# A change to a kernel

A Trainium2 kernel in raw Bass. Each change is traced through the code before it is run; then its result is given, and at the end why.

## The inputs

From the reference program:

~~~python
D_MODEL = 1024
BATCH = 1
SEQ = 256
DEPTH = 2
N_A_LAYERS = DEPTH // 2
N_B_LAYERS = DEPTH - N_A_LAYERS
D_FF = 2816
CHUNK = 128
GMLP_HALF = 2 * D_MODEL
GMLP_GROUPS = 16
GMLP_GROUP_DIM = GMLP_HALF // GMLP_GROUPS
N_HEADS = 8
QK_NOPE = 128
QK_ROPE = 64
V_DIM = 128
KV_RANK = 256
Q_RANK = 512
Q_BLOCK = 128
ROPE_THETA = 10000.0
RMS_EPS = 1e-6
LN_EPS = 1e-5
NEG_INF = -1e30
DEPTH_2 = 1
RET_HEADS = 4
RET_DK = 64
RET_DV = 128
RET_QK = RET_HEADS * RET_DK
RET_V = RET_HEADS * RET_DV
FOX_HEADS = 8
FOX_DH = 64
FOX_W = FOX_HEADS * FOX_DH
D_FF_2 = -(-8 * D_MODEL // (3 * 256)) * 256
ROPE_BASE = 10000.0
EPS = 1e-6
IN_SIZES = (RET_QK, RET_QK, RET_V, RET_V, FOX_W, FOX_W, FOX_W, FOX_HEADS, D_MODEL, D_MODEL)
IN_COLS = sum(IN_SIZES)
_drawn_inputs = setup_inputs
def setup_inputs(seed=0):
    out = dict(first_inputs(seed))
    for name, value in second_inputs(seed + 1).items():
        if name != "x":
            out[name + "_2"] = value
    return out
def setup_inputs(seed=0):
    import zlib
    import numpy as np
    out = dict(_drawn_inputs(seed))
    spreads = {}
    factors = {'ffn_post_g': 3.545,
     'mix_pre_g': 2.775,
     'gmlp_ln_g': 6.568,
     'gmlp_ln_b': 6.641,
     'gmlp_b_s': 4.179,
     'kv_norm_g': 4.416,
     'kv_a_norm_g': 4.601,
     'mla_q_norm_g': 8.0,
     'g_mix_2': 6.411,
     'g_ret_norm_2': 8.0,
     'g_fox_q_2': 8.0,
     'g_fox_k_2': 8.0,
     'g_ffn_2': 7.154}
    for name, (base, spread) in spreads.items():
        noise = np.random.default_rng([zlib.crc32(name.encode()), seed]).standard_normal(out[name].shape)
        drawn = base * np.exp(spread * noise) if base else spread * noise
        out[name] = __import__('jax').numpy.asarray(drawn.astype(out[name].dtype))
    for name, factor in factors.items():
        out[name] = (out[name] * factor).astype(out[name].dtype)
    return out
~~~

## The kernel

This version passes the check below. Parts that the changes do not touch are left out, as marked.

~~~python
from contextlib import ExitStack
import math
import numpy as np
import concourse.bass as bass
from concourse import mybir
ALU = mybir.AluOpType
ACT = mybir.ActivationFunctionType
AX_X = mybir.AxisListType.X
F32 = mybir.dt.float32
F32R = mybir.dt.float32r
I32 = mybir.dt.int32
P = 128
BANK = 512
SLOTS = 6
# ... lines 15 to 47 left out
def build(nc, a, out):
    S, D = a["x"].shape[1:]
    TT = S // P
# ... lines 51 to 69 left out
    Z_QR, Z_KR, Z_VR, Z_GT, Z_QF, Z_KF, Z_VF, Z_F, Z_AR, Z_AF = 0, 256, 512, 1024, 1536, 2048, 2560, 3072, 3080, 4104
# ... lines 71 to 73 left out
    with ctx:
# ... lines 75 to 77 left out
        def sem(name):
            if name not in sems:
                sems[name] = ctx.enter_context(nc.semaphore(name))
            return sems[name]
# ... lines 82 to 90 left out
        gpost = sb("gpost", [P, 2, D])
# ... lines 92 to 139 left out
        gfox = gpost
# ... lines 141 to 213 left out
        slot_used = [sem(f"slot_used{i}") for i in range(SLOTS)]
# ... lines 215 to 220 left out
        RET_O = [4, 5, 0, 1]
        FOX_O = [2, 3, 4, 5]
# ... lines 223 to 226 left out
        def _(sp):
            use = [0] * SLOTS
            def take(s):
                use[s] += 1
                return use[s] - 1
# ... lines 232 to 238 left out
            def gate_up(s, n, gate, up, col):
                load(s, n, (pair(s)[:, :, 0:FT], gate[:, 2 * s:2 * s + 2, bass.ds(col, FT)]),
                     (pair(s)[:, :, FT:2 * FT], up[:, 2 * s:2 * s + 2, bass.ds(col, FT)]))
            def rows(s, n, w, c):
                wc = w[:, bass.ds(c, 1), :].rearrange("p c n -> p (c n)")
                load(s, n, (raw[:, s, 0:512], wc[:, 0:512]), (raw[:, s, 512:1024], wc[:, 512:1024]))
            def chunked(w):
                return w.rearrange("(c p) n -> p c n", p=P)
            def ffn_first(w_gate, w_up):
                gate, up = chunked(w_gate), chunked(w_up)
                for s in range(4):
                    gate_up(s, take(s), gate, up, 0)
            def ffn_rest(w_gate, w_up, w_down, between=()):
                gate, up, down = chunked(w_gate), chunked(w_up), chunked(w_down)
                for f in range(2):
                    rows(4 + f, take(4 + f), down, f)
                base = [n - 1 for n in use]
                parts = len(between) + 1
                for part in range(parts):
                    with sp.Fori(1 + part * (NF - 1) // parts, 1 + (part + 1) * (NF - 1) // parts) as j:
                        for s in range(4):
                            gate_up(s, j + base[s], gate, up, j * FT)
                        for f in range(2):
                            rows(4 + f, j + base[4 + f], down, j * 2 + f)
# ... lines 263 to 279 left out
            def all_rows(slots, w):
                for c, s in enumerate(slots):
                    rows(s, take(s), w, c)
# ... lines 283 to 294 left out
            def load_post(g):
# ... lines 296 to 298 left out
                sp.dma_start(gpost[:, k % 2, :], g.partition_broadcast(P)).then_inc(sem(f"gpost_in{k % 2}"), 16)
# ... lines 300 to 305 left out
            def load_constants():
                sp.dma_start(mask[:], a["c_mask"]).then_inc(sem("mask_in"), 16)
                sp.dma_start(cos2[:], a["c_cos"].rearrange("(t p) d -> p t d", p=P)).then_inc(sem("rope2_in"), 16)
                sp.dma_start(sin2[:], a["c_sin"].rearrange("(t p) d -> p t d", p=P)).then_inc(sem("rope2_in"), 16)
                sp.dma_start(bfor[:], a["b_forget_2"][0].partition_broadcast(P)).then_inc(sem("bfor_in"), 16)
            def load_ln(dst, src, half):
                cut = slice(half * HALF // 2, (half + 1) * HALF // 2)
                sp.dma_start(dst[:, cut], src[0, cut].partition_broadcast(P)).then_inc(sem("ln_in"), 16)
            ffn_rest(a["ffn_w_gate"][0, 0], a["ffn_w_up"][0, 0], a["ffn_w_down"][0, 0],
                     (lambda: load_ln(ln_g, a["gmlp_ln_g"], 0), lambda: load_post(a["ffn_post_g"][0, 0]),
                      lambda: load_ln(ln_g, a["gmlp_ln_g"], 1), lambda: load_ws(0), lambda: load_ws(1)))
            w_in = chunked(a["gmlp_w_in"][0])
            wide(w_in, HALF, 2)
            load_ln(ln_b, a["gmlp_ln_b"], 0)
            wide(w_in, HALF + UNIT, 2)
            load_ln(ln_b, a["gmlp_ln_b"], 1)
            wide(w_in, 0, 2)
            load_post(a["mix_post_g"][0])
            wide(w_in, UNIT, 2)
            load_constants()
            all_rows(W_OUT, chunked(a["gmlp_w_out"][0]))
            ffn(a["ffn_w_gate"][0, 1], a["ffn_w_up"][0, 1], a["ffn_w_down"][0, 1],
                (lambda: load_post(a["ffn_post_g"][0, 1]), lambda: load_post(a["ffn_post_g"][1, 0])))
            dkv = chunked(a["w_dkv"])
            for c, s in enumerate(DKV):
                load(s, take(s), (pair(s)[:, 0, 0:R_KV + ROPE], dkv[:, 2 * c, :]),
                     (pair(s)[:, 1, 0:R_KV + ROPE], dkv[:, 2 * c + 1, :]))
            ukv = chunked(a["w_ukv"])
            def ukv_unit(i):
                s = UKV[i]
                w = ukv[:, i % 2, (i // 2) * UNIT:(i // 2 + 1) * UNIT]
                load(s, take(s), (raw[:, s, 0:512], w[:, 0:512]), (raw[:, s, 512:1024], w[:, 512:1024]))
            ukv_unit(0)
            ukv_unit(1)
            ffn_first(a["ffn_w_gate"][1, 0], a["ffn_w_up"][1, 0])
            ukv_unit(2)
            ukv_unit(3)
            ffn_rest(a["ffn_w_gate"][1, 0], a["ffn_w_up"][1, 0], a["ffn_w_down"][1, 0],
                     (lambda: load_post(a["mix_post_g"][1]),))
            dq = chunked(a["mla_w_dq"][0])
            for s in DQ:
                tile512(s, take(s), dq, 0)
            uq = chunked(a["mla_w_uq"][0])
            for i, s in enumerate(UQ):
                w = uq[:, i % 4, (i // 4) * 768:(i // 4 + 1) * 768]
                load(s, take(s), (raw[:, s, 0:384], w[:, 0:384]), (raw[:, s, 384:768], w[:, 384:768]))
            all_rows(WO, chunked(a["mla_w_o"][0]))
            ffn(a["ffn_w_gate"][1, 1], a["ffn_w_up"][1, 1], a["ffn_w_down"][1, 1],
                (lambda: load_post(a["ffn_post_g"][1, 1]),))
            w_in2 = chunked(a["w_in_2"][0])
            for s in range(4):
                tile512(s, take(s), w_in2, 0)
            s = 4
            load(s, take(s), (raw[:, s, 0:32].rearrange("p (c n) -> p c n", c=4), w_in2[:, 0:4, Z_F:Z_F + 8]),
                 (raw[:, s, 32:64].rearrange("p (c n) -> p c n", c=4), w_in2[:, 4:8, Z_F:Z_F + 8]))
            wide(w_in2, BANK, 5)
            sp.wait_ge(sem("h_new"), 24)
            for qk, g in ((0, a["g_fox_q_2"]), (1, a["g_fox_k_2"])):
                for head in range(H):
                    sp.dma_start(gfox[:, 0, qk * 512 + head * 64:qk * 512 + head * 64 + 64],
                                 g[0].partition_broadcast(P)).then_inc(sem("gfox_in"), 16)
            sp.dma_start(upto, a["c_upto"]).then_inc(sem("cum_c_in"), 16)
            sp.dma_start(ones, a["c_ones"]).then_inc(sem("cum_c_in"), 16)
            wide(w_in2, Z_AR, 4)
# ... lines 370 to 378 stand in the diff
                for half in range(2):
                    sp.wait_ge(sem("h_new"), 29 + 2 * t + half)
                    cut = slice(half * BANK, (half + 1) * BANK)
                    sp.dma_start(out[0, t * P:(t + 1) * P, cut], h[:, t, cut]).then_inc(sem("out_done"), 16)
            sp.wait_ge(sem("out_done"), 16 * 2 * TT)
        @block.gpsimd
        def _(pool):
            own = [0]
            def step(ins):
                own[0] += 1
                ins.then_inc(sem("pool_own"), 1)
                pool.wait_ge(sem("pool_own"), own[0])
            step(nc.gpsimd.memset(half_neg[:], -0.5))
            for name, n, scale, eps, signals, halves in roots:
                if name == "post_ffn000":
                    pool.wait_ge(sem("ws_in"), 32)
                    nc.gpsimd.affine_select(out=ws_sb, in_=ws_sb, compare_op=ALU.is_ge, fill=0.0, base=0,
                                            pattern=[[0, GROUPS], [-1, P]], channel_multiplier=1
                                            ).then_inc(sem("ws_masked"), 1)
                pool.wait_ge(*sums(name, signals))
                total = st("s_" + name)[:, 0:n]
                if halves == 2:
                    step(nc.gpsimd.tensor_tensor(total, total, st("s_" + name)[:, 1:2], ALU.add))
                step(nc.gpsimd.tensor_scalar(total, total, scale, eps, ALU.mult, ALU.add))
                nc.gpsimd.tensor_tensor(st("r_" + name), total, half_neg[:, 0:n],
                                        ALU.pow).then_inc(sem("root_ready"), 1)
                if name == "ln":
                    pool.wait_ge(sem("ln_in"), 64)
                    for t in range(TT):
                        pool.wait_ge(sem("v_normed"), t + 1)
                        step(nc.gpsimd.tensor_tensor(v_sb[:, t, :], v_sb[:, t, :], ln_g, ALU.mult))
                        nc.gpsimd.tensor_tensor(v_sb[:, t, :], v_sb[:, t, :], ln_b, ALU.add
                                                ).then_inc(sem("v_ready"), 1)
        @block.scalar
        def _(act):
            use = [0] * SLOTS
            seen = {}
            own = [0]
            def count(name, by=1):
                seen[name] = seen.get(name, 0) + by
                return seen[name]
            def high(s, n, gain=None, width=None, each=None):
                act.wait_ge(raw_in[s], n * 32 + 32)
                if not (isinstance(n, int) and n == 0):
                    act.wait_ge(slot_used[s], n)
                if gain is not None:
                    for c in range(2):
                        cut, k = slice(c * BANK, c * BANK + (width or BANK)), gain_col[gain] + 2 * s + c
                        ins = nc.scalar.activation(whi[:, s, cut], raw[:, s, cut], ACT.Copy, scale=gcol[:, k:k + 1])
                elif each is not None:
                    ins = nc.scalar.activation(whi[:, s, 0:width], raw[:, s, 0:width], ACT.Copy, scale=gcol[:, each:each + 1])
                else:
                    ins = nc.scalar.copy(whi[:, s, 0:width or UNIT], raw[:, s, 0:width or UNIT])
                ins.then_inc(hi_done[s], 1)
            def take(s):
                use[s] += 1
                return use[s] - 1
            def highs(slots, gain=None, width=None):
                for s in slots:
                    high(s, take(s), gain, width)
            def following(gain=None, width=None):
                return lambda s: high(s, take(s), gain, width)
            def gated_tile(t, pre):
                nc.scalar.activation(hid[:, t, :], ps[:, 4 + t, 0:FT], ACT.Silu, scale=st(f"r_{pre}{t}")
# ... lines 443 to 445 left out
            def ffn_first(name, pre):
# ... lines 447 to 453 left out
                act.wait_ge(slot_used[3], use[3])
                gated_tile(1, pre)
                more(3)
            def ffn_rest(name, pre, then=None):
# ... lines 458 to 466 left out
                with act.Fori(1, NF - 1) as j:
                    for s in range(3):
                        high(s, j + base[s], name)
                    act.wait_ge(slot_used[3], j + base[3])
# ... lines 471 to 480 left out
                highs([4])
                turned_tile(0)
                highs([5])
                last = slot_used[3], use[3]
# ... lines 485 to 493 left out
            def latest(s):
                return slot_used[s], use[s]
# ... lines 496 to 547 left out
            def wide(pairs, gain, root, func, dst, then, opening, between=None, before_last=None):
                base = list(use)
                def tile(i, par, more, first=False):
# ... lines 551 to 561 left out
                    act.wait_ge(slot_used[3], i * 2 + (base[3] + par))
# ... lines 563 to 589 left out
            highs([0, 1, 2, 3], "ffn00")
# ... lines 591 to 594 left out
            highs([4, 5])
# ... lines 596 to 609 left out
            highs([4, 5])
            for r in range(GROUPS // 2):
# ... lines 612 to 614 left out
                if r >= 2 and r < 7:
                    highs(W_OUT[2 * r + 2:2 * r + 4])
            done = latest(W_OUT[-1])
            after_rows("post_mix0", "pre_ffn01", done, following("ffn01"))
            highs([4, 5])
# ... lines 620 to 623 left out
            def ukv_high(i):
                high(UKV[i], take(UKV[i]), width=UNIT, each=gain_col["kva"] + i % 2)
# ... lines 626 to 651 left out
            for half in range(2):
# ... lines 653 to 656 left out
                if half == 0:
                    highs([4, 5])
# ... lines 659 to 662 left out
            def uq_high(i):
                high(UQ[i], take(UQ[i]), width=768, each=gain_col["q"] + i % 4)
# ... lines 665 to 686 left out
            def queries_out(half):
                act.wait_ge(slot_used[UQ[4 * half + 3]], q_uses[half])
# ... lines 689 to 694 left out
                act.wait_ge(sem("qrt_full"), r + 1)
                nc.scalar.copy(qrt[:, 2 * r:2 * r + 2, :].rearrange("p c n -> p (c n)"), ps[:, 0, :]
                               ).then_inc(sem("qrt_ready"), 1)
            queries_turned(0)
            uq_high(6)
            uq_high(7)
            def exponentials(kind, scale, probs, turned_probs, sums_of, after=None):
                for i in range(H + 1):
                    if i < H:
                        act.wait_ge(sem(kind + "_max_ready"), i + 1)
                        for t in range(TT):
                            blk = probs[:, i % 3, 0:P] if t == 0 else probs[:, i % 3, P:3 * P]
                            ins = nc.scalar.activation(blk, blk, ACT.Exp, bias=st(f"{kind}_nmax{i}", TT)[:, t:t + 1],
                                                       scale=scale, accum_out=sums_of(i, t))
                        ins.then_inc(sem(kind + "_exp_done"), 1)
                    if i >= 1:
                        act.wait_ge(sem(kind + "_pt_full"), i)
                        nc.scalar.copy(turned_probs[:, (i - 1) % 2, :], ps[:, 6, 0:3 * P]
                                       ).then_inc(sem(kind + "_pt_ready"), 1)
                        if after:
                            after(i - 1)
            def outputs_high(i):
                act.wait_ge(sem("flip_full"), count("flip_full"))
                nc.scalar.copy(kthi[:, i:i + 2, :].rearrange("p c n -> p (c n)"), ps[:, 7, :]
                               ).then_inc(sem("flip_high"), 1)
            def between_heads(i):
                if i == 1:
                    queries_out(1)
                    queries_turned(1)
                if i in (2, 3, 4):
                    highs(WO[2 * i - 4:2 * i - 2])
                if i in (2, 4, 6):
                    outputs_high(i - 2)
                if i == H - 1:
                    highs(WO[6:8])
            exponentials("mla", MLA_SCALE, p_sb, pt_sb, lambda i, t: st(f"mla_sum{i % 2}", TT)[:, t:t + 1], between_heads)
            outputs_high(H - 2)
            done = latest(WO[-1])
            after_rows("post_mix1", "pre_ffn11", done, following("ffn11"))
            highs([4, 5])
            ffn_first("ffn11", "pre_ffn11")
            ffn_rest("ffn11", "pre_ffn11", following("mix2"))
            after_ffn("post_ffn11", "pre_mix2", latest(5))
            act.wait_ge(sem("f_gained"), 1)
            highs([4], width=64)
            f_done = latest(4)
            wide(3, "mix2", "pre_mix2", ACT.Copy, lambda t, c: z[:, t, bass.ds(c, BANK)], following("mix2"), True)
            act.wait_ge(*f_done)
            for t in range(TT):
                ins = nc.scalar.activation(z[:, t, Z_F:Z_F + 8], ps[:, t, 0:8], ACT.Copy, scale=st(f"r_pre_mix2{t}"))
            ins.then_inc(sem("f_ready"), 1)
            act.wait_ge(sem("logf_x"), 1)
            nc.scalar.activation(logf[:, 1, :], logf[:, 1, :], ACT.Exp, scale=-1.0).then_inc(sem("logf_e"), 1)
            act.wait_ge(sem("logf_e"), 1)
            nc.scalar.activation(logf[:, 1, :], logf[:, 1, :], ACT.Ln, bias=1.0).then_inc(sem("logf_l"), 1)
            def retention_turned():
                for r in range(2):
                    act.wait_ge(sem("rqk_full"), r + 1)
                    nc.scalar.copy(turned[:, 2 * r:2 * r + 2, :].rearrange("p c n -> p (c n)"), ps[:, 2 + r, :]
                                   ).then_inc(sem("rqk_ready"), 1)
                act.wait_ge(sem("wide_read"), 2 + 8 + 6)
                for t in range(TT):
                    ins = nc.scalar.activation(z[:, t, Z_GT:Z_GT + 512], z[:, t, Z_GT:Z_GT + 512], ACT.Silu)
# ... lines 758 to 770 stand in the diff
            exponentials("fox", 1.0, p2_sb, pt2_sb, lambda i, t: st("fox_sums", TT * H)[:, t * H + i:t * H + i + 1],
                         between_heads)
            flip_high(0, 6)
            flip_high(1, 7)
            highs(OUT2[0:4])
            count("tile0_done")
            flip_high(0, 4)
            flip_high(0, 5, 4)
            flip_high(1, 6)
            flip_high(1, 7, 4)
            highs(OUT2[4:6])
            highs(OUT2[6:8])
            after_rows(None, "pre_ffn2", None, following("ffn2"))
            highs([4, 5])
            ffn_first("ffn2", "pre_ffn2")
            ffn_rest("ffn2", "pre_ffn2")
        @block.vector
        def _(dve):
            use = [0] * SLOTS
            seen = {}
            own = [0]
            def count(name, by=1):
                seen[name] = seen.get(name, 0) + by
                return seen[name]
            def mark(ins):
                own[0] += 1
                ins.then_inc(sem("dve_own"), 1)
            def settle():
                dve.wait_ge(sem("dve_own"), own[0])
            def f32(x):
                return x.bitcast(F32)
            def low(s, n, gain=None, width=None, each=None):
                dve.wait_ge(hi_done[s], n + 1)
                if gain is not None:
                    for c in range(2):
                        cut, k = slice(c * BANK, c * BANK + (width or BANK)), gain_col[gain] + 2 * s + c
                        ins = nc.vector.scalar_tensor_tensor(out=wlo[:, s, cut], in0=raw[:, s, cut], scalar=gcol[:, k:k + 1],
                                                             in1=f32(whi[:, s, cut]), op0=ALU.mult, op1=ALU.subtract)
                elif each is not None:
                    ins = nc.vector.scalar_tensor_tensor(out=wlo[:, s, 0:width], in0=raw[:, s, 0:width],
                                                         scalar=gcol[:, each:each + 1], in1=f32(whi[:, s, 0:width]),
                                                         op0=ALU.mult, op1=ALU.subtract)
                else:
                    w = slice(0, width or UNIT)
                    ins = nc.vector.tensor_tensor(wlo[:, s, w], raw[:, s, w], f32(whi[:, s, w]), ALU.subtract)
                ins.then_inc(lo_done[s], 1)
            def take(s):
                use[s] += 1
                return use[s] - 1
            def lows(slots, gain=None, width=None):
                for s in slots:
                    low(s, take(s), gain, width)
            def following(gain=None, width=None):
                return lambda s: low(s, take(s), gain, width)
            def gated_tile(t, pre, n):
                dve.wait_ge(sem("silu_done"), n)
                nc.vector.scalar_tensor_tensor(out=hid[:, t, :], in0=ps[:, 4 + t, FT:2 * FT], scalar=st(f"r_{pre}{t}"),
                                               in1=hid[:, t, :], op0=ALU.mult, op1=ALU.mult
                                               ).then_inc(sem("hid_ready"), 1)
            def ffn_first(name, pre):
                more = following(name)
                count("tile0_done")
                gated_tile(0, pre, count("silu_done"))
                for s in range(3):
# ... lines 835 to 837 left out
            def ffn_rest(name, pre, then=None):
# ... lines 839 to 864 left out
                lows([4])
                turned_tile(0)
                lows([5])
# ... lines 868 to 877 left out
            def latest(s):
                return slot_used[s], use[s]
            def acc_gained(k, t, half):
# ... lines 881 to 883 left out
                ins = nc.vector.tensor_tensor(fg[:, t, cut], ps[:, 2 * t + half, :], gpost[:, k % 2, cut], ALU.mult)
                if half:
                    ins.then_inc(sem("acc_read"), 1)
                else:
                    mark(ins)
            def renew(name, t):
# ... lines 890 to 892 left out
                for half in range(2):
                    cut = slice(half * BANK, (half + 1) * BANK)
                    nc.vector.scalar_tensor_tensor(out=h[:, t, cut], in0=fg[:, t, cut], scalar=st(f"r_{name}{t}"),
                                                   in1=h[:, t, cut], op0=ALU.mult, op1=ALU.add).then_inc(sem("h_new"), 1)
# ... lines 897 to 952 left out
            def wide(pairs, gain, then):
# ... lines 954 to 960 left out
                for s in range(4):
                    low(s, take(s), gain)
# ... lines 963 to 966 left out
            def rotate(dst, x, cos, sin, heads, tmp):
# ... lines 968 to 972 left out
                mark(nc.vector.tensor_tensor(t0, x1, c, ALU.mult))
                mark(nc.vector.tensor_tensor(t1, x2, s, ALU.mult))
                settle()
                mark(nc.vector.tensor_tensor(dst[:, :, 0:RH], t0, t1, ALU.subtract))
                settle()
                mark(nc.vector.tensor_tensor(t0, x2, c, ALU.mult))
                mark(nc.vector.tensor_tensor(t1, x1, s, ALU.mult))
                settle()
                mark(nc.vector.tensor_tensor(dst[:, :, RH:2 * RH], t0, t1, ALU.add))
# ... lines 982 to 986 left out
            mark(nc.vector.tensor_copy(posf, pos_i[:]))
            settle()
            for t in range(TT):
                mark(nc.vector.tensor_scalar(ang[:, t, :], freq, posf[:, t:t + 1], None, ALU.mult))
            settle()
            for quarter, dst in ((0.25, turns), (0.0, red)):
                mark(nc.vector.tensor_scalar(whole, ang, 1.0 / (2.0 * math.pi), quarter, ALU.mult, ALU.add))
                settle()
                mark(nc.vector.tensor_scalar(whole, whole, ROUND, -ROUND, ALU.add, ALU.add))
                settle()
                src = ang
                for part in TWO_PI:
                    for t in range(TT):
                        mark(nc.vector.scalar_tensor_tensor(out=dst[:, t, :], in0=whole[:, t, :], scalar=-part,
                                                            in1=src[:, t, :], op0=ALU.mult, op1=ALU.add))
                    settle()
                    src = dst
                mark(nc.vector.tensor_scalar(dst, dst, quarter * 2.0 * math.pi, PI_DOWN, ALU.add, ALU.min))
# ... lines 1005 to 1008 left out
            lows([0, 1, 2, 3], "ffn00")
            flip_low(1, 6)
            flip_low(1, 7, 4)
            lows([4, 5])
# ... lines 1013 to 1020 left out
            for k in range(2 * V_TILES):
                if k + 1 < 2 * V_TILES:
                    lows([0, 1, 2, 3], "mix0")
                else:
                    lows([0, 1, 2, 3])
                if k < V_TILES:
                    dve.wait_ge(sem("wide_read"), 2 + k + 1)
                    for t in range(TT):
                        mark(nc.vector.bn_stats(st("bn", 48)[:, (4 * t + k) * 6:(4 * t + k) * 6 + 6],
                                                v_sb[:, t, k * BANK:(k + 1) * BANK]))
                if k == V_TILES - 1:
                    settle()
                    for t in range(TT):
                        mark(nc.vector.bn_aggr(st("mv", 16)[:, 2 * t:2 * t + 2], st("bn", 48)[:, 24 * t:24 * t + 24]))
# ... lines 1035 to 1037 left out
                if V_TILES <= k < V_TILES + TT:
                    t = k - V_TILES
                    nc.vector.tensor_scalar(v_sb[:, t, :], v_sb[:, t, :], mv[:, t, 0:1], st("r_ln")[:, t:t + 1],
                                            ALU.subtract, ALU.mult).then_inc(sem("v_normed"), 1)
            def mix(r):
                dve.wait_ge(sem("spatial_full"), r + 1)
                for g in (2 * r, 2 * r + 1):
                    k = gain_col["bs"] + g
                    ug = u_sb[:, :, g * GD:(g + 1) * GD]
                    ins = nc.vector.scalar_tensor_tensor(
                        out=ug, in0=ps[:, 4 + r % 2, (g % 2) * S:(g % 2) * S + S].rearrange("p (n d) -> p n d", n=TT),
                        scalar=gcol[:, k:k + 1], in1=ug, op0=ALU.add, op1=ALU.mult)
# ... lines 1050 to 1052 left out
            for r in range(GROUPS // 2):
# ... lines 1054 to 1056 left out
                if r == 0:
                    lows([4, 5])
                if r >= 2 and r < 7:
                    lows(W_OUT[2 * r + 2:2 * r + 4])
            done = latest(W_OUT[-1])
            after_rows("post_mix0", 1, done, following("ffn01"))
            lows([4, 5])
# ... lines 1064 to 1067 left out
            def ukv_low(i):
                low(UKV[i], take(UKV[i]), width=UNIT, each=gain_col["kva"] + i % 2)
# ... lines 1070 to 1073 left out
            for t in range(TT):
                ins = nc.vector.tensor_tensor_reduce(out=fg[:, t, 0:R_KV], in0=ckv[:, t, 0:R_KV], in1=ckv[:, t, 0:R_KV],
                                                     scale=1.0, scalar=0.0, op0=ALU.mult, op1=ALU.add,
# ... lines 1077 to 1085 left out
            for t in range(TT):
                ins = nc.vector.tensor_scalar(ckv[:, t, 0:R_KV], ckv[:, t, 0:R_KV], st("r_kva")[:, t:t + 1], None, ALU.mult)
# ... lines 1088 to 1099 left out
            for half in range(2):
                dve.wait_ge(*v_done[half])
                nc.vector.tensor_copy(v_mla[:, :, half * 512:(half + 1) * 512], ps[:, 6:8, :]).then_inc(sem("v_read"), 1)
                if half == 0:
                    lows([4, 5])
# ... lines 1105 to 1108 left out
            def uq_low(i):
                low(UQ[i], take(UQ[i]), width=768, each=gain_col["q"] + i % 4)
# ... lines 1111 to 1130 left out
            def softmax(kind, scale, probs, add_mask, after, normalise=True):
                def masked(i):
# ... lines 1133 to 1138 left out
                    mark(nc.vector.tensor_reduce(mx[:, 0:1], probs[:, i % 3, 0:P], AX_X, ALU.max))
                    mark(nc.vector.tensor_reduce(mx[:, 1:2], probs[:, i % 3, P:3 * P], AX_X, ALU.max))
                    settle()
                    nc.vector.tensor_scalar(st(f"{kind}_nmax{i}", TT), mx, -scale, None, ALU.mult
                                            ).then_inc(sem(kind + "_max_ready"), 1)
                def normed(i):
                    dve.wait_ge(sem(kind + "_exp_done"), i + 1)
                    rcp = st(f"{kind}_rcp{i % 2}", TT)
                    mark(nc.vector.reciprocal(rcp, st(f"{kind}_sum{i % 2}", TT)))
                    settle()
                    nc.vector.tensor_scalar(probs[:, i % 3, 0:P], probs[:, i % 3, 0:P], rcp[:, 0:1], None, ALU.mult)
                    nc.vector.tensor_scalar(probs[:, i % 3, P:3 * P], probs[:, i % 3, P:3 * P], rcp[:, 1:2], None,
                                            ALU.mult).then_inc(sem(kind + "_p_ready"), 1)
# ... lines 1152 to 1160 left out
            def between_heads(i):
# ... lines 1162 to 1165 left out
                if i in (2, 3, 4):
                    lows(WO[2 * i - 4:2 * i - 2])
                if i == H - 1:
                    lows(WO[6:8])
# ... lines 1170 to 1172 left out
            def mla_mask(i, dst):
                nc.vector.scalar_tensor_tensor(out=dst[:, 0:P], in0=ps[:, 4 + i % 2, 0:P], scalar=st("r_q0"),
                                               in1=mask[:, 0:P], op0=ALU.mult, op1=ALU.add)
                return nc.vector.scalar_tensor_tensor(out=dst[:, P:3 * P], in0=ps[:, 4 + i % 2, P:3 * P],
                                                      scalar=st("r_q1"), in1=mask[:, P:3 * P],
                                                      op0=ALU.mult, op1=ALU.add)
# ... lines 1179 to 1182 left out
            lows([4, 5])
            ffn_first("ffn11", "pre_ffn11")
            ffn_rest("ffn11", "pre_ffn11", following("mix2"))
            after_ffn("post_ffn11", 5, latest(5))
            s = 4
            dve.wait_ge(raw_in[s], 32 * use[s] + 32)
            f_raw = raw[:, s, 0:8 * KC].rearrange("p (c n) -> p c n", c=KC)
            k = gain_col["mix2"]
            nc.vector.tensor_tensor(f_raw, f_raw, gcol[:, k:k + KC].unsqueeze(2).to_broadcast([P, KC, 8]), ALU.mult
                                    ).then_inc(sem("f_gained"), 1)
            lows([4], width=64)
            count("tile0_done")
            wide(3, "mix2", following("mix2"))
            dve.wait_ge(sem("f_ready"), 1)
            dve.wait_ge(sem("bfor_in"), 16)
            for t in range(TT):
                mark(nc.vector.tensor_tensor(logf[:, 0, 8 * t:8 * t + 8], z[:, t, Z_F:Z_F + 8], bfor[:], ALU.add))
            settle()
            nc.vector.scalar_tensor_tensor(out=logf[:, 1, :], in0=logf[:, 0, :], scalar=-1.0, in1=logf[:, 0, :],
                                           op0=ALU.mult, op1=ALU.max).then_inc(sem("logf_x"), 1)
            mark(nc.vector.tensor_scalar(logf[:, 2, :], logf[:, 0, :], 0.0, None, ALU.min))
            settle()
            for k in range(3):
                lows([0, 1, 2, 3], "mix2")
                if k == 0:
                    dve.wait_ge(sem("wide_read"), 2 + 8 + 6)
                    dve.wait_ge(sem("rope2_in"), 32)
                    for t in range(TT):
                        rotate(ro_t[:, t, :].rearrange("p (h r) -> p h r", h=8),
                               z[:, t, 0:512].rearrange("p (h r) -> p h r", h=8), cos2[:, t, :], sin2[:, t, :], 8, st_sb)
                if k == 1:
                    squares = turned.rearrange("p a b -> p (a b)").rearrange("p (t n) -> p t n", t=TT)
                    mark(nc.vector.tensor_tensor(squares, z[:, :, Z_QF:Z_QF + 1024], z[:, :, Z_QF:Z_QF + 1024], ALU.mult))
                    settle()
                    for qk, name in enumerate(("foxq", "foxk")):
                        nc.vector.tensor_reduce(st("s_" + name).rearrange("p (t h) -> p t h", t=TT),
                                                squares[:, :, qk * 512:qk * 512 + 512].rearrange("p t (h r) -> p t h r", h=H),
                                                AX_X, ALU.add).then_inc(sem("sum_ready"), 1)
                    dve.wait_ge(sem("logf_l"), 1)
                    nc.vector.tensor_tensor(logf[:, 0, :], logf[:, 2, :], logf[:, 1, :], ALU.subtract
                                            ).then_inc(sem("logf_ready"), 1)
                    settle()
                    dve.wait_ge(*sums("foxk", 1))
                    nc.vector.memset(st("rotated2"), 0.0).then_inc(sem("r_rotated"), 1)
                if k == 2:
                    for qk, name in enumerate(("foxq", "foxk")):
                        dve.wait_ge(*rooted(name))
                        for t in range(TT):
                            zh = z[:, t, Z_QF + qk * 512:Z_QF + qk * 512 + 512].rearrange("p (h r) -> p h r", h=H)
                            mark(nc.vector.tensor_tensor(zh, zh, st("r_" + name)[:, 8 * t:8 * t + 8].unsqueeze(2)
                                                         .to_broadcast([P, H, 64]), ALU.mult))
            settle()
            dve.wait_ge(sem("cum_full"), 1)
            nc.vector.tensor_copy(cum.rearrange("p t h -> p (t h)"), ps[:, 2, 0:16]).then_inc(sem("cum_ready"), 1)
            dve.wait_ge(sem("cumt_full"), 1)
            nc.vector.tensor_scalar(ncumt, ps[0:8, 3, 0:S], -1.0, None, ALU.mult).then_inc(sem("ncumt_ready"), 1)
            dve.wait_ge(sem("gfox_in"), 16 * 2 * H)
            for t in range(TT):
                zz = z[:, t, Z_QF:Z_QF + 1024]
                ins = nc.vector.tensor_tensor(zz, zz, gfox[:, 0, :], ALU.mult)
            ins.then_inc(sem("fqk_normed"), 1)
            dve.wait_ge(sem("decay_in"), 16)
            for i in range(HR):
                dve.wait_ge(sem("rst_full"), i + 1)
                if i >= 2:
# ... lines 1248 to 1261 stand in the diff
                mark(nc.vector.bn_stats(st("bn", 48)[:, 6 * k:6 * k + 6], ps[:, t, i * P:(i + 1) * P]))
            settle()
            for k in range(TT * HR):
                mark(nc.vector.bn_aggr(st("mv", 16)[:, 2 * k:2 * k + 2], st("bn", 48)[:, 6 * k:6 * k + 6]))
            settle()
            nc.vector.tensor_copy(st("s_ret"), mv[:, :, 1]).then_inc(sem("sum_ready"), 1)
            for k in range(TT * HR):
                t, i = divmod(k, HR)
                mark(nc.vector.scalar_tensor_tensor(out=ro_t[:, t, i * P:(i + 1) * P], in0=ps[:, t, i * P:(i + 1) * P],
                                                    scalar=mv[:, k, 0:1], in1=z[:, t, Z_GT + i * P:Z_GT + (i + 1) * P],
                                                    op0=ALU.subtract, op1=ALU.mult))
            dve.wait_ge(*rooted("ret"))
            settle()
            for t in range(TT):
                rt = ro_t[:, t, :].rearrange("p (h n) -> p h n", h=HR)
                nc.vector.tensor_tensor(rt, rt, st("r_ret")[:, HR * t:HR * (t + 1)].unsqueeze(2).to_broadcast([P, HR, P]),
# ... lines 1278 to 1283 stand in the diff
                                               in1=mask[:, 0:P], op0=ALU.add, op1=ALU.add)
                return nc.vector.scalar_tensor_tensor(out=dst[:, P:3 * P], in0=ps[:, 4 + i % 2, P:3 * P],
                                                      scalar=cum[:, 1, i:i + 1], in1=mask[:, P:3 * P],
                                                      op0=ALU.add, op1=ALU.add)
            dve.wait_ge(sem("cum_ready"), 1)
            def fox_out(half):
                dve.wait_ge(sem("fpv_full"), half + 1)
                for t in range(TT):
                    k = t * H + half * 4
                    rcp = st("fox_rcp", TT * H)[:, k:k + 4]
                    mark(nc.vector.reciprocal(rcp, st("fox_sums", TT * H)[:, k:k + 4]))
                    settle()
                    nc.vector.tensor_tensor(
                        z[:, t, Z_QF + half * S:Z_QF + (half + 1) * S].rearrange("p (h d) -> p h d", h=4),
                        ps[:, 7, t * S:(t + 1) * S].rearrange("p (h d) -> p h d", h=4),
                        rcp.unsqueeze(2).to_broadcast([P, 4, 64]), ALU.mult).then_inc(sem("fo_ready"), 1)
            def between_heads(i):
                if i == 5:
                    fox_out(0)
                    lows(FOX_O[2:4])
                    yf_done[0] = latest(FOX_O[3])
                if i == 6:
                    dve.wait_ge(*yr_done)
                    for t in range(TT):
                        ins = nc.vector.tensor_tensor(fg[:, t, :], acc(t), z[:, t, Z_AR:Z_AR + D], ALU.mult)
                    ins.then_inc(sem("yr_read"), 1)
            softmax("fox", 1.0, p2_sb, fox_mask, between_heads, normalise=False)
            fox_out(1)
            flip_low(0, 6)
            flip_low(1, 7)
            lows(OUT2[0:2])
            for t in range(TT):
                zf = z[:, t, Z_AF:Z_AF + D]
                if t == 0:
                    tile0()
                    dve.wait_ge(sem("yr_read"), 1)
                else:
                    dve.wait_ge(*yf_done[0])
                mark(nc.vector.tensor_tensor(zf, acc(t), zf, ALU.mult))
                settle()
                nc.vector.tensor_tensor(fg[:, t, :], fg[:, t, :], zf, ALU.add).then_inc(sem("merged"), 1)
                if t == 0:
                    lows(OUT2[2:4])
                    flip_low(0, 4)
                    flip_low(0, 5, 4)
            flip_low(1, 6)
            flip_low(1, 7, 4)
            lows(OUT2[4:6])
            lows(OUT2[6:8])
            done = latest(OUT2[7])
            after_rows(None, None, done, following("ffn2"))
            lows([4, 5])
            ffn_first("ffn2", "pre_ffn2")
            ffn_rest("ffn2", "pre_ffn2")
            for t, done in enumerate(((sem("tile0_done"), count("tile0_done")), latest(5))):
                dve.wait_ge(*done)
                for half in range(2):
                    cut = slice(half * BANK, (half + 1) * BANK)
                    nc.vector.tensor_tensor(h[:, t, cut], ps[:, 2 * t + half, :], h[:, t, cut], ALU.add
                                            ).then_inc(sem("h_new"), 1)
        @block.tensor
        def _(pe):
            use = [0] * SLOTS
            seen = {}
# ... lines 1348 to 1363 left out
            def take(s):
                use[s] += 1
                return use[s] - 1
# ... lines 1367 to 1383 left out
            def tile_product(n_of, bank=4):
                for s in range(4):
# ... lines 1386 to 1391 left out
                    ins.then_inc(slot_used[s], 1)
            def opening(k, n_of, width=BANK):
                base = seen["kt_ready"] - 2
                for t in range(TT):
                    for s in range(4):
# ... lines 1397 to 1405 left out
                        if t:
                            ins.then_inc(slot_used[s], 1)
# ... lines 1408 to 1414 left out
            def row_unit(slots, c, last):
                s = slots[c]
                made(s, take(s))
                for t in range(TT):
                    ins = row_chunk(s, c, t, c == 0, last)
                ins.then_inc(slot_used[s], 1)
            def end_rows(slots, chunks, k):
                tail = range(chunks - 4, chunks)
                for t in range(TT):
                    for c in tail:
                        if t == 0:
                            made(slots[c], take(slots[c]))
# ... lines 1427 to 1429 left out
                        if t:
                            ins.then_inc(slot_used[slots[c]], 1)
# ... lines 1432 to 1437 left out
            def ffn_first(k):
                opening(k, lambda s: use[s])
                for s in range(4):
                    take(s)
            def ffn_rest():
# ... lines 1443 to 1454 left out
                def down(j, first=False):
                    pe.wait_ge(sem("ht_low"), j + (b_ht + 1))
                    for f in range(2):
# ... lines 1458 to 1460 left out
                        ins.then_inc(slot_used[4 + f], 1)
                def gate_up(j, t):
                    for s in range(4):
# ... lines 1464 to 1468 left out
                        if t:
                            ins.then_inc(slot_used[s], 1)
# ... lines 1471 to 1495 left out
                for f in range(2):
                    down_chunk(f, 1, True).then_inc(slot_used[4 + f], 1)
# ... lines 1498 to 1544 left out
            def gmlp_out(r):
                pe.wait_ge(sem("kt_ready"), kt_base + r + 1)
                for c in (2 * r, 2 * r + 1):
                    s = W_OUT[c]
                    made(s, take(s))
                    for t in range(TT):
                        ins = row_chunk(s, c, t, c == 0, False)
                    ins.then_inc(slot_used[s], 1)
# ... lines 1553 to 1575 left out
            for s in range(4):
                take(s)
            pe.wait_ge(sem("ckv_ready"), TT)
            tile_product(lambda s: use[s])
            for s in range(4):
                take(s)
# ... lines 1582 to 1593 left out
            for half in range(2):
                units = UKV[2 * half:2 * half + 2]
                for s in units:
                    made(s, take(s))
# ... lines 1598 to 1608 left out
                for t in range(TT):
                    for c, s in enumerate(units):
                        ins = product(ps[:, 6 + t, :], kt(8 + c, t),
                                      slot(s, lambda x: x.rearrange("p (h n) -> p h n", h=4)[:, :, P:2 * P]), c == 0, c == 1)
                        if t == TT - 1:
                            ins.then_inc(slot_used[s], 1)
# ... lines 1615 to 1619 left out
            for s in range(4):
                take(s)
# ... lines 1622 to 1625 left out
            def q_rope(half):
                units = UQ[4 * half:4 * half + 4]
                for s in units:
                    made(s, take(s))
# ... lines 1630 to 1635 left out
            def q_nope(half, b):
                units = UQ[4 * half:4 * half + 4]
                for e in range(2):
                    at_ = (2 * b + e) * QW
                    for c, s in enumerate(units):
                        ins = product(ps[:, NOPE_BANK[half][b], e * S:(e + 1) * S], slot(s, lambda x: x[:, at_:at_ + P]), kt(c),
                                      c == 0, c == 3)
                        if b and e:
                            ins.then_inc(slot_used[s], 1)
# ... lines 1645 to 1713 left out
            made(4, take(4))
# ... lines 1715 to 1717 left out
            ins.then_inc(slot_used[4], 1)
# ... lines 1719 to 1722 left out
            def gate_step(s):
# ... lines 1724 to 1728 left out
                ins.then_inc(slot_used[s], 1)
# ... lines 1730 to 1800 left out
            def ret_out(i):
# ... lines 1802 to 1806 left out
                if 2 <= i < 6:
                    row_unit(RET_O, i - 2, i == 5)
# ... lines 1809 to 1819 left out
            for t in range(TT):
                pe.wait_ge(sem("kt_ready"), fox_kt - 1 + t)
                for c in range(4):
                    if t == 0:
                        made(FOX_O[c], take(FOX_O[c]))
                    elif c == 3:
                        flip_merged(0)
                    ins = row_chunk(FOX_O[c], c, t, c == 0, c == 3)
                    if t:
                        ins.then_inc(slot_used[FOX_O[c]], 1)
                if t == 0:
                    ins.then_inc(sem("tile0_done"), 1)
            for t in range(TT):
                pe.wait_ge(sem("kt_ready"), fox_kt + 2 * t + 1)
                for c in range(4):
                    if t == 0:
                        made(OUT2[c], take(OUT2[c]))
# ... lines 1837 to 1839 left out
                    if t:
                        ins.then_inc(slot_used[OUT2[c]], 1)
# ... lines 1842 to 1860 left out
~~~

## The check

Each version is built for the chip and then run in the instruction-level simulator with its race detector on. The run must end, and the outputs must be finite and agree with the reference within bounds. A version can fail by a data race, a semaphore race, a deadlock, NaN or inf, wrong values, a read of memory that it has not written, or a refusal by the build. The simulator fills memory that was never written with NaN and refuses most reads of bytes that still belong to an earlier tile.

## Change 1, to the kernel above

~~~diff
--- before.py
+++ after.py
@@ -370,9 +370,9 @@
             sp.dma_start(decay, a["c_decay"].rearrange("p (h n) -> p h n", h=HR)).then_inc(sem("decay_in"), 16)
             sp.dma_start(gfox[:, 1, 0:512], a["g_ret_norm_2"][0].partition_broadcast(P)).then_inc(sem("gret_in"), 16)
             all_rows(RET_O, chunked(a["w_ret_o_2"][0]))
-            all_rows(FOX_O, chunked(a["w_fox_o_2"][0]))
             sp.wait_ge(sem("rst_ready"), HR)
             sp.dma_start(sel[0:8], a["c_sel"].rearrange("k (h q) -> k h q", h=8)).then_inc(sem("sel_in"), 16)
+            all_rows(FOX_O, chunked(a["w_fox_o_2"][0]))
             all_rows(OUT2, chunked(a["w_out_2"][0]))
             ffn(a["w_gate_2"][0], a["w_up_2"][0], a["w_down_2"][0])
             for t in range(TT):
@@ -758,13 +758,13 @@
                 ins.then_inc(sem("gate_ready"), 1)
             wide(2, "mix2", "pre_mix2", ACT.Sigmoid, lambda t, c: z[:, t, bass.ds(c + Z_AR, BANK)], following(), False,
                  before_last=retention_turned)
-            highs(RET_O[0:2])
             for r in range(4):
                 act.wait_ge(sem("fqk_full"), r + 1)
                 nc.scalar.copy(turned[:, 2 * r:2 * r + 2, :].rearrange("p c n -> p (c n)"), ps[:, 4 + r, :]
                                ).then_inc(sem("fqk_ready"), 1)
             flip_high(0, 6)
             flip_high(1, 7)
+            highs(RET_O[0:2])
             def between_heads(i):
                 if i == 4:
                     highs(FOX_O[2:4])
@@ -1248,14 +1248,13 @@
                     dve.wait_ge(sem("rpv_done"), i - 1)
                 nc.vector.tensor_tensor(st_sb[:, i % 2, :], ps[:, 4 + i % 2, 0:3 * P], decay[:, i, :], ALU.mult
                                         ).then_inc(sem("rst_ready"), 1)
+                if i == 2:
+                    dve.wait_ge(sem("gret_in"), 16)
+                    dve.wait_ge(sem("gate_ready"), 1)
+                    for t in range(TT):
+                        gate = z[:, t, Z_GT:Z_GT + 512]
+                        mark(nc.vector.tensor_tensor(gate, gate, gpost[:, 1, 0:512], ALU.mult))
                 lows([i])
-            lows(RET_O[0:2])
-            yr_done = slot_used[RET_O[3]], use[RET_O[3]]
-            dve.wait_ge(sem("gret_in"), 16)
-            dve.wait_ge(sem("gate_ready"), 1)
-            for t in range(TT):
-                gate = z[:, t, Z_GT:Z_GT + 512]
-                mark(nc.vector.tensor_tensor(gate, gate, gpost[:, 1, 0:512], ALU.mult))
             dve.wait_ge(sem("rpv_done"), HR)
             for k in range(TT * HR):
                 t, i = divmod(k, HR)
@@ -1278,6 +1277,8 @@
                                         ALU.mult).then_inc(sem("ro_ready"), 1)
             flip_low(0, 6)
             flip_low(1, 7)
+            lows(RET_O[0:2])
+            yr_done = slot_used[RET_O[3]], use[RET_O[3]]
             yf_done = [None]
             def fox_mask(i, dst):
                 nc.vector.scalar_tensor_tensor(out=dst[:, 0:P], in0=ps[:, 4 + i % 2, 0:P], scalar=cum[:, 0, i:i + 1],
~~~

### Trace

1. The diff, hunk by hunk.
 - SP: `all_rows(FOX_O, ...)` (slots 2, 3, 4, 5) moves from before `sp.wait_ge(sem("rst_ready"), HR)` and the `sel` DMA to after both. Touches `raw`, `raw_in`.
 - ACT: `highs(RET_O[0:2])` (slots 4, 5) moves from before the four `fqk` copies to after `flip_high(1, 7)`. Touches `whi`, `hi_done`.
 - DVE loop: the `gret_in`/`gate_ready` waits and the gate multiply by `gpost[:, 1, 0:512]` move into trip i == 2, ahead of `lows([i])`.
 - DVE: `lows(RET_O[0:2])` and `yr_done` move to after `flip_low(1, 7)`.

2. Hunk 1: which tile is lowered by `lows([i])` in the loop `for i in range(HR)`? SP loads slots 0..3 with `w_in2` tiles: one by `tile512`, five by `wide(w_in2, BANK, 5)` (columns 512 to 3072, 5 x 512), four by `wide(w_in2, Z_AR, 4)` (3080 to 5128, 4 x 512). That is ten loads per slot. On DVE, `ffn_rest("ffn11", ..., following("mix2"))` lowers tile 0 and `wide(3, "mix2", ...)` covers three pairs, six tiles (the later wait is `2 + 8 + 6`), so seven are done. `for k in range(3): lows([0, 1, 2, 3], "mix2")` makes ten. The body of `wide` is partly left out, so the count is tested in the next step by elimination.

3. The next loads into slots 0..3 after the ten are `RET_O[2:4]` = slots 0, 1 and `FOX_O[0:2]` = slots 2, 3. The only DVE lowers for those four units are `lows([i])`: `lows(RET_O[0:2])` takes slots 4, 5, `lows(FOX_O[2:4])` takes slots 4, 5, and both are ungained like `lows([i])`. PE calls `made(FOX_O[c], take(FOX_O[c]))` for c = 0 and 1, so slots 2 and 3 need that lowering. ACT's matching highs come from `following()` without a gain in `wide(2, "mix2", ...)`. The count of ten agrees. Hence `lows([2])` lowers FOX_O[0] and `lows([3])` lowers FOX_O[1].

4. Running the DVE loop, HR = 4 (`RET_HEADS`).
 - i = 0: `rst_ready` becomes 1; `lows([0])` needs RET_O[2], loaded before the SP wait.
 - i = 1: `rst_ready` becomes 2; `lows([1])` needs RET_O[3], also loaded before it.
 - i = 2: `rst_ready` becomes at most 3, then the gate block, then `lows([2])`, which begins `dve.wait_ge(hi_done[s], n + 1)` for FOX_O[0].
 - i = 3: its increment to 4 stands behind `lows([2])` on the same DVE queue.

5. Can `hi_done[2]` rise for FOX_O[0]? `high` starts with `act.wait_ge(raw_in[s], n * 32 + 32)`; both 16-increments of that load must arrive. They come from `rows(2, ...)` inside `all_rows(FOX_O, ...)`, which SP now issues after `sp.wait_ge(sem("rst_ready"), HR)`, value 4. The printed increment of `rst_ready` is the DVE multiply into `st_sb`, one per trip. SP waits for 4, DVE stands at 3 waiting for ACT, ACT waits for SP. The cycle closes on every schedule. Before the change the load preceded that wait, so no such edge existed. If ACT's stall at `high(2)` inside `wide(2)` holds back the gate projections, or `retention_turned`, and the trips never start, `rst_ready` merely stops lower; the cycle remains.

6. Hunk 2: do the later highs of slots 4, 5 starve PE? PE takes RET_O units in `row_unit(RET_O, i - 2, i == 5)` within `ret_out` at i = 2 and beyond. The lines around the `fqk` fills are left out, so their place against `ret_out` is open; ACT is stopped before this in any case.

7. Hunk 3: is the gate multiply ordered? It follows `gret_in` >= 16, for the `gfox[:, 1, 0:512]` DMA (`gfox = gpost`, so the same bytes), and `gate_ready` >= 1, raised after the last Silu. All operands are SBUF. The Trainium skill (VectorE) warns that DRAIN does not make a same-engine read-after-write safe; the reader of the gate is the `ro_t` `scalar_tensor_tensor`, and two `settle()` calls after `bn_stats` and `bn_aggr` cover the marked multiplies. This closes.

8. Hunk 4: does `yr_done` change value? It is `use[1]`. No `lows` on slot 1 lies between the old and the new place, so it keeps its value and still precedes `between_heads(6)`. Slots 4 and 5 are lowered in the same relative order, before `lows(FOX_O[2:4])`. The later lows sit after the `ro_ready` work, which needs `rpv_done`; whether PE takes a RET_O unit before that lies in omitted lines.

9. Ranking: the certain fault is SP's wait for `rst_ready` >= 4 placed ahead of the FOX_O loads, which trips 2 and 3 of the DVE loop need to finish. The remaining moves show no earlier race or wrong value. The forecast is a three-way hang of SP, ACT and DVE, before the outputs are written.

Verdict before the run: it deadlocks (chance of passing: 3 in 100).

### Result

The version deadlocked.

~~~text
DeadlockException: Deadlock detected!
simulate(): machine quiescent with 24 timeline(s) still parked — deadlock:
  core 0 I-1466: parked on SemWait { wait: SyncWait { sync_type: semaphore, id: 143, ant_name: Some("rst_ready"), wait_mode: sem_ge_imm, wait_value: Some(4), wait_reg: None }, receive_overhead_ns: 0 }
  core 0 I-1767: parked on SemWait { wait: SyncWait { sync_type: semaphore, id: 147, ant_name: Some("sum_ready"), wait_mode: sem_ge_imm, wait_value: Some(45), wait_reg: None }, receive_overhead_ns: 35 }
  core 0 I-3038: parked on SemWait { wait: SyncWait { sync_type: semaphore, id: 102, ant_name: Some("raw_in2"), wait_mode: sem_ge_imm, wait_value: Some(2304), wait_reg: None }, receive_overhead_ns: 4 }
  core 0 I-4493: parked on SemWait { wait: SyncWait { sync_type: semaphore, id: 108, ant_name: Some("hi_done2"), wait_mode: sem_ge_imm, wait_value: Some(72), wait_reg: None }, receive_overhead_ns: 7 }
  core 0 I-8087: parked on SemWait { wait: SyncWait { sync_type: semaphore, id: 143, ant_name: Some("rst_ready"), wait_mode: sem_ge_imm, wait_value: Some(4), wait_reg: None }, receive_overhead_ns: 29 }
[cut]
~~~

## Trying a fix

Step 5 found this cycle. I-1466 is likely SP at `rst_ready` 4, I-3038 ACT at `raw_in2` 2304 = 32 x 72, and I-4493 DVE at `hi_done2` 72, all for FOX_O[0]. Only FOX_O[0:2] must load before SP's wait; FOX_O[2:4] can stay behind it.

~~~diff
--- before.py
+++ after.py
@@ -371,7 +371,10 @@
             sp.dma_start(gfox[:, 1, 0:512], a["g_ret_norm_2"][0].partition_broadcast(P)).then_inc(sem("gret_in"), 16)
             all_rows(RET_O, chunked(a["w_ret_o_2"][0]))
+            fox_rows = chunked(a["w_fox_o_2"][0])
+            all_rows(FOX_O[0:2], fox_rows)
             sp.wait_ge(sem("rst_ready"), HR)
             sp.dma_start(sel[0:8], a["c_sel"].rearrange("k (h q) -> k h q", h=8)).then_inc(sem("sel_in"), 16)
-            all_rows(FOX_O, chunked(a["w_fox_o_2"][0]))
+            for c in range(2, 4):
+                rows(FOX_O[c], take(FOX_O[c]), fox_rows, c)
             all_rows(OUT2, chunked(a["w_out_2"][0]))
             ffn(a["w_gate_2"][0], a["w_up_2"][0], a["w_down_2"][0])
~~~

Slots 2 and 3 now load before SP waits, so trips 2 and 3 can finish and `rst_ready` reaches 4. The explicit `c` keeps weight chunks 2 and 3 for slots 4 and 5, and each slot's load count is unchanged. `sel` no longer has to follow slots 4 and 5, whose RET_O lowering now comes late. The remaining risk is the order in left-out PE lines around the flips and the moved gate multiply, so a pass is likely but not certain. Chance of passing: 82 in 100.

The patched version passed the check.

The run confirms that splitting the loads ends the deadlock; the patched version was not run on a chip. It cures the fault and gives up the late load for slots 2 and 3. "Only FOX_O[0:2] must load before SP's wait" is proved for FOX_O[0] alone: trip 3 raises `rst_ready` to 4 before `lows([3])`. Whether FOX_O[1] must precede rests on left-out lines. The three queue owners were read off as likely. No run tested the moved ACT and DVE blocks alone.

## Why change 1 failed

The rule comes from the code: a wait must not precede, on its queue, work that its own increments need. Before the change, the SP queue issued all four FOX_O loads ahead of its wait, which kept the DVE trips independent of it. The Trainium skill's page on debugging hangs lists unsatisfiable semaphore waits as a cause, so a chip would hang too (not run).

The trace in hindsight. The forecast was right. Steps 4 and 5 decided it, and they hold.

Step 3 assigned `following()` to the matching highs with the body of `wide` partly left out. The parked waits on `raw_in2` and `hi_done2` support it, since both give n = 71.

Step 5 left open whether the trips start at all. The park on `hi_done2` likely shows that DVE passed the `gate_ready` wait and reached `lows([2])`.

Steps 6 and 8 left the place of PE's RET_O units open. The patched version keeps the moved ACT and DVE blocks and passes, so the simulator accepts them together with the split loads.

To carry over. When a load is moved behind a semaphore wait on the DMA-issuing queue, list every increment that wait needs and check, slot by slot, that none of them needs the moved load first, directly or through another engine.
